# A change to a kernel

A Trainium2 kernel in raw Bass for eight cores. Each change is traced through the code before it is run; then its result is given, and at the end why.

## The inputs

From the reference program:

~~~python
D_MODEL = 1024
BATCH = 4
SEQ = 4096
DEPTH = 1
D_MIX = 2 * D_MODEL
D_POOL = D_MIX // 2
D_MLSTM = D_MIX - D_POOL
POOL_WINDOWS = (2, 4, 8, 16)
N_POOL_GROUPS = len(POOL_WINDOWS)
POOL_GROUP_DIM = D_POOL // N_POOL_GROUPS
N_HEADS = 4
HEAD_DIM = D_MLSTM // N_HEADS
QKV_BLOCK = 4
N_QKV_BLOCKS = D_MLSTM // QKV_BLOCK
CONV_WIDTH = 5
CHUNK = 128
N_DIRS = 2
EPS = 1e-6
NEG_INF = -1e30
def setup_inputs(seed: int = 0) -> dict:
    key = jax.random.key(seed)
    ks = jax.random.split(key, 20)
    nrm = jax.random.normal
    f32 = jnp.float32
    x = nrm(ks[0], (BATCH, SEQ, D_MODEL), f32)
    norm_in_g = 1.0 + 0.1 * nrm(ks[1], (DEPTH, D_MODEL), f32)
    w_in = nrm(ks[2], (DEPTH, D_MODEL, 2 * D_MIX), f32) * D_MODEL ** -0.5
    pool_w = nrm(ks[3], (DEPTH, N_POOL_GROUPS, POOL_GROUP_DIM, POOL_GROUP_DIM), f32) * POOL_GROUP_DIM ** -0.5
    pool_scale = 1.0 + 0.1 * nrm(ks[4], (DEPTH, D_POOL), f32)
    conv_w = nrm(ks[5], (DEPTH, CONV_WIDTH, D_MLSTM), f32) * CONV_WIDTH ** -0.5
    conv_b = 0.01 * nrm(ks[6], (DEPTH, D_MLSTM), f32)
    w_q = nrm(ks[7], (DEPTH, N_QKV_BLOCKS, QKV_BLOCK, QKV_BLOCK), f32) * QKV_BLOCK ** -0.5
    w_k = nrm(ks[8], (DEPTH, N_QKV_BLOCKS, QKV_BLOCK, QKV_BLOCK), f32) * QKV_BLOCK ** -0.5
    w_v = nrm(ks[9], (DEPTH, N_QKV_BLOCKS, QKV_BLOCK, QKV_BLOCK), f32) * QKV_BLOCK ** -0.5
    w_gates = nrm(ks[10], (DEPTH, N_DIRS, 3 * D_MLSTM, 2 * N_HEADS), f32) * (3 * D_MLSTM) ** -0.5
    b_i = 0.1 * nrm(ks[11], (DEPTH, N_DIRS, N_HEADS), f32)
    b_f = jnp.linspace(3.0, 6.0, N_HEADS, dtype=f32) + 0.1 * nrm(ks[12], (DEPTH, N_DIRS, N_HEADS), f32)
    b_gates = jnp.concatenate([b_i, b_f], axis=-1)
    mh_norm_w = 1.0 + 0.1 * nrm(ks[13], (DEPTH, D_MLSTM), f32)
    skip_w = 1.0 + 0.1 * nrm(ks[14], (DEPTH, D_MLSTM), f32)
    w_out = nrm(ks[15], (DEPTH, D_MIX, D_MODEL), f32) * D_MIX ** -0.5
    norm_out_g = 1.0 + 0.1 * nrm(ks[16], (D_MODEL,), f32)
    return {"x": x, "norm_in_g": norm_in_g, "w_in": w_in, "pool_w": pool_w, "pool_scale": pool_scale,
            "conv_w": conv_w, "conv_b": conv_b, "w_q": w_q, "w_k": w_k, "w_v": w_v,
            "w_gates": w_gates, "b_gates": b_gates, "mh_norm_w": mh_norm_w, "skip_w": skip_w,
            "w_out": w_out, "norm_out_g": norm_out_g}
~~~

## The kernel

This version passes the check below. Parts that the changes do not touch are left out, as marked.

~~~python
import numpy as np
import concourse.bass as bass
import concourse.mybir as mybir
from concourse.bass_utils import run_bass_kernel_spmd
F32 = mybir.dt.float32
BF16 = mybir.dt.bfloat16
AF = mybir.ActivationFunctionType
ALU = mybir.AluOpType
D = 1024
SEQ = 4096
NOWN = 2048
EPS = 1e-6
POOL_WINDOWS = (2, 4, 8, 16)
BAND_AT = [0, 130, 262, 398]
BAND_END_AT = [542, 671, 801, 933]
N_BAND = 1072
N_TPE = 9
def merged(*lists):
    placed = []
    for n, elements in enumerate(lists):
        total = sum(w for w, _ in elements) or 1.0
        at = 0.0
        for j, (w, steps) in enumerate(elements):
            placed.append((at / total, n, j, steps))
            at += w
    placed.sort(key=lambda p: p[:3])
    return [s for p in placed for s in p[3]]
def x_list(tiles):
    out = []
    for x in tiles:
        ahead = [("xstat", x + 2)] if x + 2 < 32 and x not in (3, 4) else []
        if x == 5:
            out += [(1.0, [("xstat", 5)]), (1.0, [("xstat", 6)])]
        turn = [("xT", x), ("uTd" if x % 2 else "uTa", x)] if x < N_TPE else [("xtr", x)]
        more = [("xdma", x + 3)] if 5 <= x + 3 < 32 else []
        out.append((1.0, [("xn", x)] + ahead))
        out.append((1.0, turn + more + ([("utst", x // 4)] if x % 4 == 3 and x >= 15 else [])))
    return out
def a_list(b):
    out = [(0.0, [("edge", 0)] if b == 0 else [("halo", b)] + ([("edge", 7)] if b == 7 else []))]
    if b == 0:
        for cc in range(8):
            out.append((2.0, [("mx", 0, cc), ("mxh", cc)]))
            if cc >= 1:
                out.append((1.1, [("conv", 0, cc - 1)]))
        out.append((1.1, [("conv", 0, 7)]))
        return out
    for cc in range(8):
        out.append((1.7, [("mx", b, cc)] + ([("wld", "mz")] if b == 7 and cc == 7 else [])))
    for cc in range(8):
        out.append((1.1, [("conv", b, cc)]))
    if b >= 4:
        out.append((0.0, [("cst", b)]))
        for cc in range(8):
            out.append((0.25, [("q", b, cc)]))
        out.append((0.0, [("qst", b)]))
    return out
def kv_list(T):
    return [(0.5, [("vt", T, 0)]), (0.5, [("vt", T, 1), ("va1", T)] + ([("vrst", T)] if T >= 16 else []))]
def scan_list(d, T, kv=()):
    upd = T != (31 if d == 0 else 16)
    out = [(0.6, [("S", 0, T), ("srst", T), ("ctst", T)])] + list(kv) if d == 0 else []
    def u(h):
        return [("U", d, T, h), ("X", d, T, h)] if upd else []
    def cb(h):
        return [("cb", d, T, h)] if upd else []
    def ev(h):
        return [("hf", T, h)] if d == 0 else [("ho", T, h)]
    out.append((0.8, [("B", d, T, 0)]))
    out.append((1.4, [("dn", d, T, 0)] + u(0)))
    out.append((1.4, ev(0) + ev(1) + cb(0) + u(1)))
    out.append((0.8, cb(1) + [("B", d, T, 1)]))
    out.append((1.4, [("dn", d, T, 1)] + u(2)))
    out.append((1.4, ev(2) + ev(3) + cb(2) + u(3)))
    out.append((0.1, cb(3) + ([("hfst", T)] if d == 0 and T < 30 else [])))
    return out
def b_list(b):
    out = [(2.0, [("ct", T) for T in range(4 * b, 4 * b + 4)] + [("gate", b), ("gb1", b)]), (3.5, [("gexp", b), ("gln", b)])]
    if b < 4:
        out += [(2.0, [("suf", b)]), (0.8, [("gc", b), ("gz", b)]), (1.0, [("gx", b)])]
        for T in range(4 * b, 4 * b + 4):
            out += kv_list(T)
        out.append((0.8, []))
        for h in range(4):
            out.append((1.0, [("UU", b, h), ("X1", b, h)] + ([("cb", 0, 15, h)] if b == 3 else [])))
        return out
    out += [(0.8, [("gc", b), ("gz", b)]), (1.0, [("gx", b)])]
    out += kv_list(4 * b)
    for T in range(4 * b, 4 * b + 4):
        out += scan_list(0, T, kv_list(T + 1) if T % 4 != 3 else ())
        if b == 7 and T < 31:
            out.append((0.0, [("wld", "out", T - 28)]))
    return out
def px_elements(T):
    return [(1.75, [("px", T, 0)]), (1.75, [("px", T, 1)])]
def bulk_list(p):
    first, second = px_elements(2 * p + 1), px_elements(2 * p) if p >= 8 else []
    if p == 15:
        return first + second + [(1.75, [("mz", p, j)]) for j in range(4)]
    out = first + [(1.75, [("pz", p + 1, 0)]), (1.75, [("pz", p + 1, 1)])]
    out += [(0.35, [("band", p + 1, 0)]), (1.75, [("pz", p + 1, 2)]), (0.35, [("band", p + 1, 1)]), (1.75, [("pz", p + 1, 3)])]
    if p == 7:
        return out + [(0.35, [("band", 8, 2)]), (0.35, [("band", 8, 3)])]
    out += [(0.0, ([("wld", "out", 3)] if p == 14 else []) + [("ldu", p - 1)]), (0.35, [("band", p + 1, 2)]), second[0], (0.35, [("band", p + 1, 3)]), second[1]]
    return out + [(1.75, [("mz", p, j)]) for j in range(4)]
def fa_list(T):
    return [(2.5, [("bn", T)]), (2.0, [("rs", T)]), (0.5, [("nm", T)]), (2.5, [("hn", T)]), (0.5, [("sct", T)]),
            (1.5, [("hT", T), ("ymt", T)]), (5.0, [("ym", T)])]
def fb_list(T):
    return [(3.5, [("wo", T, 0), ("oo", T, 0)]), (4.5, [("wo", T, 1), ("oo", T, 1)]), (1.5, [("osq", T)]), (1.0, [("os", T)]),
            (1.0, [("outt", T), ("outst", T)])]
def fold_lists(b):
    if b == 0:
        return [(0.3, [("bdt", i)]) for i in range(32)] + [(0.3, [("fold", cc)]) for cc in range(8)] + [(0.3, [("foldev",)])]
    if b == 1:
        return [(1.5, [("aq", h), ("aqev", h)]) for h in range(2)] + [(0.5, [("ldpw",)])]
    if b == 2:
        return [(1.0, [("pws", g)]) for g in range(4)] + [(1.0, [("pfold", i)]) for i in range(4)]
    if b == 3:
        return [(1.0, [("pfold", i)]) for i in range(4, 16)]
    return []
WEIGHTS_AT = {2: [("wld", "pxT")], 4: [("wld", "pz")]}
def order():
    steps = [("xdma", x) for x in range(5)] + [("cd", 0), ("xstat", 0), ("cd", 1), ("xstat", 1), ("cd", 2)]
    for x in range(5):
        steps += [s for _, e in x_list([x]) for s in e] + {0: [("cd", 3)], 1: [("wld", "mx")], 2: [("cd", 4)]}.get(x, [])
    for b in range(8):
        steps += WEIGHTS_AT.get(b, [])
        steps += merged(a_list(b), b_list(b - 1) if b > 0 else [], x_list([x for x in range(4 * b + 5, 4 * b + 9) if x < 32]),
                        fold_lists(b))
        if b == 7:
            steps += [("ldu", 14)]
    bulk = []
    for p in range(14, 6, -1):
        bulk += bulk_list(p)
    share = sum(w for w, _ in bulk) / 16
    steps += merged(b_list(7), bulk_list(15))
    steps += [("ldx", 30), ("ldx", 29)]
    for T in range(31, 15, -1):
        if T >= 17:
            steps += [("ldc", T - 1), ("ldqv", T - 1)]
        if T == 30:
            steps += [("ldx", 31)]
        if 16 <= T <= 28:
            steps += [("ldx", T)]
        if T == 30:
            steps += [("ldh", 29)]
        if 17 <= T <= 29:
            steps += [("ldh", T - 1)]
        part, w = [], 0.0
        while bulk and (w + bulk[0][0] / 2 <= share * 1.001 or T == 16):
            part.append(bulk.pop(0))
            w += part[-1][0]
        steps += merged(scan_list(1, T) + ([(6.0, [])] if T <= 17 else []), fa_list(T + 1) if T < 31 else [], fb_list(T + 2) if 16 < T < 30 else [], part)
    steps += merged(fa_list(16) + [(3.0, [])], fb_list(18) + fb_list(17)) + [s for _, e in fb_list(16) for s in e]
    return steps
def mm_drain(st):
    kind = st[0]
    return {"xT": ("dve", "uTd") if kind == "xT" and st[1] % 2 else ("act", "uTa"), "mx": ("act", "mx"),
            "conv": ("act", "conv"), "q": ("dve", "q"), "gate": ("dve", "gb1"), "gc": ("act", "gx"), "vt": ("dve", "vt"), "S": ("dve", "SR"), "px": ("act", "px"),
            "pz": ("act", "pz"), "mz": ("act", "mz"), "band": ("dve", "band"), "hT": ("dve", "ymt"), "wo": ("dve", "oo"),
            "aq": ("dve", "aqev"), "pfold": ("act", "pfold")}.get(kind)
class Plan:
    def __init__(self, steps):
        self.steps = steps
        self.nth, self.total = {}, {}
        self.use, self.freed = {}, {"mm": [], "pd": [], "bb": []}
        for st in steps:
            self.total[st[0]] = self.total.get(st[0], 0) + 1
            assert st not in self.nth, st
            self.nth[st] = self.total[st[0]]
            if st[0] == "S":
                self.nth[("SR",) + st[1:]] = self.nth[st]
            kind = st[0]
            if kind == "fold" and st[1] == 0:
                self.take("pd", ("fold",), "dve", ("foldev",))
            elif mm_drain(st):
# ... lines 178 to 181 left out
            elif kind == "U":
                self.take("pd", st, "dve", ("X",) + st[1:])
            elif kind == "B" and st[1] == 0:
                self.take("bb", st, "act", ("hf", st[2], 2 * st[3] + 1))
            elif kind == "B":
                self.take("bb", st, "dve", ("ho", st[2], 2 * st[3] + 1))
    def take(self, ring, st, engine, drain):
        self.use[st] = len(self.freed[ring])
        self.freed[ring].append((engine, drain))
class Lane:
    def __init__(self, name, eng, sems, plan):
        self.name, self.eng, self.sems, self.plan = name, eng, sems, plan
        self.seen = {}
    def wait_ge(self, sem, n):
        if n > self.seen.get(sem, 0):
            self.eng.wait_ge(self.sems[sem], n)
            self.seen[sem] = n
    def after(self, engine, *step):
        self.wait_ge(engine + "_" + step[0], self.plan.nth[step])
class Sems(dict):
    def __init__(self, nc):
        super().__init__()
        self.nc = nc
    def __missing__(self, name):
        self[name] = self.nc.alloc_semaphore(name="s_" + name)
        return self[name]
class K:
    pass
def bank_free(pe, ring, depth, st):
    u = pe.plan.use[st]
    if u >= depth:
        engine, drain = pe.plan.freed[ring][u - depth]
        pe.after(engine, *drain)
def mm(lane, k, *st):
    return k.MM[lane.plan.use[st] % 4]
def build_program():
    nc = bass.Bass("TRN2", target_bir_lowering=False)
    k = K()
    def din(name, shape, dt=F32):
        return nc.dram_tensor(name, shape, dt, kind="ExternalInput").ap()
    k.xl = din("xl", [SEQ, D])
    k.w_in = din("w_in", [D, 4 * D])
    k.w_pxT = din("w_pxT", [D, D])
    k.w_out = din("w_out", [2 * D, D])
    k.pool_w = din("pool_w", [1024, 256])
    k.w4 = din("w4", [128, 32 * 4])
# ... lines 228 to 233 left out
    k.bands = din("bands", [128, N_BAND])
    k.out = nc.dram_tensor("out", [NOWN, D], F32, kind="ExternalOutput").ap()
    def dscr(name, shape, dt):
        return nc.dram_tensor(name, shape, dt, kind="Internal").ap()
# ... lines 238 to 246 left out
    def area(size):
        o = at[0]
        at[0] += (size + 31) // 32 * 32
        return o
    def sb(name, shape, dt, offset):
        return nc.alloc_sbuf_tensor_at("sb_" + name, shape, dt, offset=offset)
    def fresh(name, shape, dt):
        n = 1
        for s in shape[1:]:
            n *= s
        return sb(name, shape, dt, area(n * (4 if dt == F32 else 2)))
    o_wmx = area(16384)
    k.WMX = sb("w_mx", [128, 8, D], BF16, o_wmx)
    k.WMZ = sb("w_mz", [128, 8, D], BF16, o_wmx)
    k.WPX = fresh("w_px", [128, 8, D], BF16)
    k.WPZ = fresh("w_pz", [128, 8, D], BF16)
# ... lines 263 to 265 left out
    k.BND = fresh("bnd", [128, N_BAND], BF16)
# ... lines 267 to 300 left out
    k.PWS = sb("pws", [128, 8, 256], BF16, o_cb + 12288)
    o = area(18944)
    k.G_IN = sb("g_in", [128, D], F32, o)
    k.CD = sb("cd", [128, 40, 128], BF16, o + 4096)
# ... lines 305 to 316 left out
    k.WO = sb("w_out", [128, 16, D], BF16, o)
# ... lines 318 to 331 left out
    k.WPXT = sb("w_pxt", [128, 8, D], BF16, o)
# ... lines 333 to 341 left out
    k.MM = [nc.alloc_psum_tensor(f"ps_mm{i}", [128, 512], F32) for i in range(4)]
    k.BB = nc.alloc_psum_tensor("ps_bb", [128, 2, 512], F32)
    k.PD = nc.alloc_psum_tensor("ps_pd", [128, 2, 512], F32)
# ... lines 345 to 353 left out
    for i in range(3):
        nc.sync.wait_ge(sems[f"outst{i}"], 16 * len([T for T in range(16, 32) if T % 3 == i]))
    return nc
def nth_of(T, ring):
    return len([t for t in range(16, T + 1) if t % ring == T % ring])
def sp_program(sp, k):
    s, e = sp.sems, sp.eng
    for kind, *a in sp.plan.steps:
# ... lines 362 to 384 left out
        elif kind == "utst":
            b = a[0]
            wait_u(sp, 4 * b + 3)
            if b == 3:
                e.dma_start(out=k.UT15_s[:, :, :], in_=k.UT[1][:, :, 384:512]).then_inc(s["utst1"], 16)
            else:
                for i in range(2):
                    e.dma_start(out=k.UT_s[b - 4, :, i, :, :], in_=k.UT[b % 2][:, :, i * 256:(i + 1) * 256]).then_inc(s[f"utst{b % 2}"], 16)
        elif kind == "cst":
            b = a[0]
# ... lines 395 to 402 left out
        elif kind == "ct":
            T = a[0]
# ... lines 405 to 409 left out
            e.dma_start_transpose(out=k.CT[T % 4][:].rearrange("p (c q) -> p c q", q=128),
                                  in_=k.CTB[(T // 4) % 2][:, T % 4, :, :].rearrange("p c q -> p (c q)")).then_inc(s[f"ct{T % 4}"], 16)
        elif kind == "ctst":
            T = a[0]
            sp.wait_ge(f"ct{T % 4}", 16 * (T // 4 + 1))
            e.dma_start(out=k.CT_s[T - 16, :, :], in_=k.CT[T % 4][:]).then_inc(s[f"ctst{T % 4}"], 16)
        elif kind == "srst":
            T = a[0]
            sp.after("dve", "SR", 0, T)
            e.dma_start(out=k.SR_s[T - 16, :, :].rearrange("p (h t) -> p h t", t=128), in_=k.SR[:, :, :]).then_inc(s["srst"], 16)
        elif kind == "vrst":
            T = a[0]
            sp.after("dve", "vt", T, 1)
            sp.after("pool", "va1", T)
            e.dma_start(out=k.VAR_s[T - 16, :, :].rearrange("p (h e) -> p h e", e=257),
                        in_=k.VAR[T % 2][:, :, :]).then_inc(s[f"vrst{T % 2}"], 16)
        elif kind == "hfst":
            T = a[0]
# ... lines 428 to 434 left out
        elif kind == "ldu":
# ... lines 436 to 444 left out
            if p == 7:
                sp.wait_ge("utst1", 16)
                e.dma_start(out=k.UTP[1][:, :, 128:256], in_=k.UT15_s[:, :, :]).then_inc(s["ldu1"], 16)
            else:
                b = p // 2
                sp.wait_ge(f"utst{b % 2}", {4: 32, 5: 48, 6: 64, 7: 80}[b])
                e.dma_start(out=k.UTP[p % 2][:, :, :], in_=k.UT_s[b - 4, :, p % 2, :, :]).then_inc(s[f"ldu{p % 2}"], 16)
        elif kind == "ldc":
            T = a[0]
# ... lines 454 to 462 left out
        elif kind == "ldqv":
            T = a[0]
# ... lines 465 to 472 left out
            if T <= 29:
                sp.after("pe", "U", 1, T + 2, 3)
            sp.wait_ge(f"vrst{T % 2}", 16 * nth_of(T, 2))
            e.dma_start(out=k.VA3[T % 2][:, :, :], in_=k.VAR_s[T - 16, :, :].rearrange("p (h e) -> p h e", e=257)).then_inc(s[f"ldqv{T % 2}"], 16)
            sp.after("pe", "vt", 31, 1)
            sp.after("dve", "xn", 31)
            sp.wait_ge(f"ctst{T % 4}", 16 * (T // 4 - 3))
            e.dma_start(out=k.CT3[T % 2][:], in_=k.CT_s[T - 16, :, :]).then_inc(s[f"ldqv{T % 2}"], 16)
            sp.wait_ge("srst", 16 * (T - 15))
            e.dma_start(out=k.ST[T % 2][:, :, :], in_=k.SR_s[T - 16, :, :].rearrange("p (h t) -> p h t", t=128)).then_inc(s[f"ldqv{T % 2}"], 16)
        elif kind == "ldh":
            T = a[0]
# ... lines 485 to 494 left out
        elif kind == "ldx":
            T = a[0]
# ... lines 497 to 502 left out
            elif T == 29:
                sp.after("pe", "vt", 31, 1)
                sp.after("pe", "gate", 7)
                sp.after("pe", "conv", 7, 7)
            else:
                sp.wait_ge(f"outst{T % 3}", 16 * ldx_nth(T + 3))
            e.dma_start(out=k.OO[T % 3][:], in_=k.xl[T * 128:(T + 1) * 128, :]).then_inc(s[f"ldx{T % 3}"], 16)
        elif kind == "outst":
            T = a[0]
            sp.after("dve", "outt", T)
            e.dma_start(out=k.out[(T - 16) * 128:(T - 15) * 128, :], in_=k.OO[T % 3][:]).then_inc(s[f"outst{T % 3}"], 16)
def ct_free(lane, T):
    if T < 20:
        lane.after("pe", "UU", T // 4 - 1 if T < 16 else 3, 3)
    else:
        lane.after("pe", "U", 0, T - 4, 3)
        lane.wait_ge(f"ctst{T % 4}", 16 * ((T - 4) // 4 - 3))
def c_of(lane, k, T):
    if T == 31:
        lane.after("act", "conv", 7, 7)
        return k.CTB[1][:, 3, :, :]
    lane.wait_ge(f"ldc{T % 3}", 16 * (ldx_nth(T) - (1 if T % 3 == 1 else 0)))
    return k.C3[T % 3]
def qv_of(lane, k, T):
    if T == 31:
        lane.after("dve", "q", 7, 7)
        lane.after("dve", "vt", 31, 1)
        lane.after("pool", "va1", 31)
        lane.after("dve", "SR", 0, 31)
        lane.wait_ge("ct3", 128)
        return k.QTB[1][:, 3, :, :], k.VAR[1], k.CT[3], k.SR
    lane.wait_ge(f"ldqv{T % 2}", 64 * ((31 - T) // 2 + (1 - T % 2)))
    return k.Q3[T % 2], k.VA3[T % 2], k.CT3[T % 2], k.ST[T % 2]
def ldx_nth(T):
    return len([t for t in range(T, 32) if t % 3 == T % 3])
def xt_of(x):
    return x if x in (3, 4) else x % 3
def xt_nth(x):
    return len([t for t in range(x + 1) if xt_of(t) == xt_of(x)])
def wait_turned(lane, x):
    if x < N_TPE:
        lane.after(*(("dve", "uTd", x) if x % 2 else ("act", "uTa", x)))
    else:
        lane.wait_ge(f"tr{x % 2}", 16 * sum(2 if t % 4 == 0 else 1 for t in range(N_TPE + (x - N_TPE) % 2, x + 1, 2)))
def wait_u(lane, x):
    wait_turned(lane, x)
    if x >= 1:
        wait_turned(lane, x - 1)
def pool_program(pool, k):
    s, e = pool.sems, pool.eng
    w_in_v = k.w_in.rearrange("(kc p) c -> p kc c", p=128)
    e.dma_start(out=k.IDB[:], in_=k.ident[:, :], max_dma_last_dim=4096).then_inc(s["c_idb"], 16)
    load_w_mx(pool, k, w_in_v, 0)
    e.memset(k.MH[:], -0.5).then_inc(s["pool_mh"], 1)
    e.memset(k.SUF[:, 3, :], 0.0).then_inc(s["pool_suf3"], 1)
    pool.wait_ge("pool_mh", 1)
    for kind, *a in pool.plan.steps:
        if kind == "xstat":
            x = a[0]
            c = (x % 4) * 4
            pool.after("act", "xstat", x)
            if x >= 4:
                pool.after("dve", "xn", x - 4)
            e.tensor_scalar_add(out=k.SSR[:, c + 1:c + 2], in0=k.SSR[:, c:c + 1], scalar1=EPS).then_inc(s["pool_xms"], 1)
            pool.wait_ge("pool_xms", x + 1)
            e.tensor_tensor(out=k.SSR[:, c + 2:c + 3], in0=k.SSR[:, c + 1:c + 2], in1=k.MH[:, 0:1],
                            op=ALU.pow).then_inc(s["pool_xstat"], 1)
        elif kind == "cd":
            j = a[0]
            pool.wait_ge("c_idb", 16)
# ... lines 573 to 575 left out
        elif kind == "edge":
            if a[0] == 0:
                e.memset(k.MXT[0][:, :, 0:2], 0.0).then_inc(s["pool_edge"], 1)
            else:
                pool.after("pe", "conv", 5, 7)
                pool.after("pe", "gate", 5)
                pool.after("pe", "vt", 23, 1)
                e.memset(k.MXT[1][:, :, 514:516], 0.0).then_inc(s["pool_edge"], 1)
        elif kind == "halo":
            b = a[0]
            pool.after("act", "mx", b - 1, 7)
            if b >= 2:
                pool.after("pe", "conv", b - 2, 7)
                pool.after("pe", "gate", b - 2)
                pool.after("pe", "vt", 4 * (b - 2) + 3, 1)
            e.tensor_copy(out=k.MXT[b % 2][:, :, 0:4], in_=k.MXT[(b - 1) % 2][:, :, 512:516]).then_inc(s["pool_halo"], 1)
        elif kind == "suf":
            b = a[0]
            n = 2 * b
            pool.after("act", "gln", b)
            pool.wait_ge("pool_suf3", 1)
            e.tensor_copy(out=k.SUF[:, 2, :], in_=k.SPL[:, 3, 0:4])
# ... lines 598 to 602 left out
        elif kind == "va1":
            T = a[0]
# ... lines 605 to 611 left out
                pool.after("act", "gx", T // 4)
                vaf_free(pool, T)
                var_free(pool, T)
                e.tensor_copy(out=k.VAF[i][:, :, 256:257], in_=k.GA[:, T - 16, 0:4].unsqueeze(2))
                e.tensor_copy(out=k.VAR[T % 2][:, :, 256:257], in_=k.GA[:, T - 16, 4:8].unsqueeze(2)).then_inc(s["pool_va1"], 1)
        elif kind == "wld":
            if a[0] == "mx":
                pool.wait_ge("xt3", 16)
                load_w_mx(pool, k, w_in_v, 1)
                pool.wait_ge("xt4", 16)
                load_w_mx(pool, k, w_in_v, 2)
                load_w_mx(pool, k, w_in_v, 3)
            elif a[0] == "pxT":
                e.dma_start(out=k.WPXT[:, :, :], in_=k.w_pxT.rearrange("(k p) d -> p k d", p=128),
                            max_dma_last_dim=4096).then_inc(s["c_wpxt"], 16)
            elif a[0] == "pz":
                e.dma_start(out=k.WPZ[:, :, :], in_=w_in_v[:, :, D:2 * D], max_dma_last_dim=4096).then_inc(s["c_wpz"], 16)
                e.dma_start(out=k.BND[:], in_=k.bands[:, :], max_dma_last_dim=4096).then_inc(s["c_bnd"], 16)
            elif a[0] == "mz":
                pool.after("pe", "mx", 7, 7)
                e.dma_start(out=k.WMZ[:, :, :], in_=w_in_v[:, :, 3 * D:4 * D], max_dma_last_dim=4096).then_inc(s["c_wmz"], 16)
            else:
                w_out_v = k.w_out.rearrange("(k p) d -> p k d", p=128)
                part = a[1]
                if part == 0:
                    wait_u(pool, 31)
                    pool.after("dve", "xn", 31)
                elif part == 2:
                    pool.wait_ge("utst0", 64)
                elif part == 3:
                    pool.wait_ge("utst1", 80)
                    pool.after("pe", "pz", 15, 3)
                    pool.after("pe", "mz", 15, 3)
                if part < 3:
                    pool.after("pe", "S", 0, 28 + part)
                k0, k1 = ((12, 16), (9, 12), (0, 4), (4, 9))[part]
                e.dma_start(out=k.WO[:, k0:k1, :], in_=w_out_v[:, k0:k1, :], max_dma_last_dim=4096).then_inc(s["c_wo"], 16)
        elif kind == "rs":
            T = a[0]
            pool.after("dve", "bn", T)
            if T < 31:
                pool.after("act", "hn", T + 1)
            n = 31 - T
            e.tensor_scalar_add(out=k.RS[:, 0:4], in0=k.MV[:, :, 1], scalar1=EPS).then_inc(s["pool_rs1"], 1)
            pool.wait_ge("pool_rs1", n + 1)
            e.tensor_tensor(out=k.RS[:, 4:8], in0=k.RS[:, 0:4], in1=k.MH[:, 0:4], op=ALU.pow).then_inc(s["pool_rs"], 1)
        elif kind == "sct":
            T = a[0]
            c = c_of(pool, k, T)
# ... lines 661 to 664 left out
        elif kind == "ym":
            T = a[0]
# ... lines 667 to 670 left out
            pool.wait_ge("pool_tadd", 32 - T)
            pool.after("act", "mz", p, 3)
            if T <= 29:
                pool.after("pe", "wo", T + 2, 1)
# ... lines 675 to 678 left out
        elif kind == "os":
            T = a[0]
# ... lines 681 to 687 left out
            e.tensor_tensor(out=k.SS[:, 2:3], in0=k.SS[:, 1:2], in1=k.MH[:, 0:1], op=ALU.pow).then_inc(s["pool_os"], 1)
def load_w_mx(pool, k, w_in_v, j):
    pool.eng.dma_start(out=k.WMX[:, :, j * 256:(j + 1) * 256], in_=w_in_v[:, :, 2 * D + j * 256:2 * D + (j + 1) * 256],
                       max_dma_last_dim=4096).then_inc(pool.sems[f"c_wmx{j}"], 16)
def vaf_free(lane, T):
    if 4 <= T < 20:
        lane.after("pe", "UU", T // 4 - 1 if T < 16 else 3, 3)
    elif T >= 20:
        lane.after("pe", "B", 0, T - 4, 1)
        lane.after("pe", "U", 0, T - 4, 3)
def var_free(lane, T):
    if T >= 18:
        lane.wait_ge(f"vrst{T % 2}", 16 * nth_of(T - 2, 2))
    else:
        lane.after("pe", "gc", 3)
        lane.after("pe", "pfold", 15)
def act_program(act, k):
    s, e = act.sems, act.eng
    for kind, *a in act.plan.steps:
        if kind == "xstat":
            x = a[0]
            c = (x % 4) * 4
            act.wait_ge(f"xt{xt_of(x)}", 16 * xt_nth(x))
            if x >= 4:
                act.after("pool", "xstat", x - 4)
            if x >= 1:
                act.after("act", "xstat", x - 1)
            e.activation(out=k.JUNK[:], in_=k.XT[xt_of(x)][:], func=AF.Square, scale=1.0 / 32, accum_out=k.SSR[:, c:c + 1]).then_inc(s["act_xstat"], 1)
        elif kind == "uTa":
# ... lines 717 to 721 left out
            op = e.activation(out=k.UT[b % 2][:, :, i * 128:(i + 1) * 128], in_=src, func=AF.Copy)
            if x >= 4 and i == 0:
                op = e.activation(out=k.UT[(b - 1) % 2][:, :, 512:514], in_=src[:, :, 0:2], func=AF.Copy)
            op.then_inc(s["act_uTa"], 1)
        elif kind == "mxh":
            cc = a[0]
            act.after("pe", "mxh", cc)
            e.activation(out=k.MXT[0][:, cc, 2:4], in_=k.BB[:, cc % 2, 0:2], func=AF.Copy).then_inc(s["act_mxh"], 1)
        elif kind == "mx":
            b, cc = a
            act.after("pe", "mx", b, cc)
            if b >= 2:
                act.after("pe", "conv", b - 2, 7)
                act.after("pe", "gate", b - 2)
                act.after("pe", "vt", 4 * (b - 2) + 3, 1)
                act.after("pool", "halo", b - 1)
            n = 510 if b == 7 else 512
            e.activation(out=k.MXT[b % 2][:, cc, 4:4 + n], in_=mm(act, k, kind, *a)[:, 0:n], func=AF.Copy).then_inc(s["act_mx"], 1)
        elif kind == "conv":
            b, cc = a
            act.after("pe", "conv", b, cc)
            act.wait_ge("c_sm", 16)
            if b >= 2:
# ... lines 745 to 759 left out
        elif kind == "gx":
            b = a[0]
            GP = mm(act, k, "gc", b)
# ... lines 763 to 837 left out
        elif kind == "hn":
            T = a[0]
# ... lines 840 to 848 left out
        elif kind == "osq":
            T = a[0]
# ... lines 851 to 855 left out
def wait_ut_free(lane, x):
    b = x // 4
    if b == 2:
        lane.after("pe", "mxh", 7)
    elif b > 2:
        lane.after("pe", "mx", b - 2, 7)
    if b >= 5:
        lane.wait_ge(f"utst{b % 2}", {5: 16, 6: 32, 7: 48}[b])
def dve_program(dve, k):
    s, e = dve.sems, dve.eng
    for kind, *a in dve.plan.steps:
# ... lines 867 to 920 left out
            e.tensor_tensor(out=k.ZG[:, :, :], in0=mm(dve, k, "gate", b)[:, 0:64].rearrange("p (t g) -> p t g", g=16),
                            in1=k.GBIAS.unsqueeze(1).broadcast_to([128, 4, 16]), op=ALU.add).then_inc(s["dve_gb1"], 1)
        elif kind == "gz":
            b = a[0]
            GP = mm(dve, k, "gc", b)
# ... lines 926 to 1005 left out
        elif kind == "ho":
            T, h = a
            HF = k.HF3[(31 - T) % 3]
# ... lines 1009 to 1015 left out
        elif kind == "bn":
            T = a[0]
            HF = k.HF3[(31 - T) % 3]
# ... lines 1019 to 1028 left out
        elif kind == "nm":
            T = a[0]
# ... lines 1031 to 1033 left out
        elif kind == "ymt":
            T = a[0]
# ... lines 1036 to 1063 left out
        elif kind == "outt":
            T = a[0]
# ... lines 1066 to 1071 left out
def ypt_of(p):
    return (15 - p) % 3
def u_of(lane, k, p):
    if p == 15:
        wait_u(lane, 31)
        return k.UT[1][:, :, 256:512]
    lane.wait_ge(f"ldu{p % 2}", 16 * ((15 - p) // 2 + (1 if p % 2 == 0 else 0)))
    return k.UTP[p % 2]
def pe_program(pe, k):
    s, e = pe.sems, pe.eng
    for st in pe.plan.steps:
        kind, a = st[0], st[1:]
        if st in pe.plan.use and kind not in ("UU", "U", "B"):
# ... lines 1085 to 1145 left out
        elif kind == "gc":
# ... lines 1147 to 1155 left out
            else:
                e.matmul(ps[:, 0:16], lhsT=k.LF, rhs=k.SPL[:, :, 0:4], start=True, stop=True)
                e.matmul(ps[:, 16:32], lhsT=k.LR, rhs=k.SPL[:, :, 4:8], start=True, stop=True)
                e.matmul(ps[:, 32:64], lhsT=k.ONES, rhs=k.SPL[:, :, :], start=True, stop=True).then_inc(s["pe_gc"], 1)
        elif kind == "vt":
            T, half = a
            b, i = T // 4, T % 4
            pe.after("act", "mx", b, 7)
            if b == 0:
                pe.after("act", "mxh", 7)
# ... lines 1166 to 1174 left out
        elif kind == "UU":
            b, h = a
            bank_free(pe, "pd" if h % 2 == 0 else "bb", 1, st)
            pair = k.PD if h % 2 == 0 else k.BB
            pe.after("dve", "vt", 4 * b + 3, 1)
            for i in range(4):
                pe.wait_ge(f"ct{i}", 16 * (b + 1))
            pe.after("pool", "va1", 4 * b + 3)
            for i in range(4):
                for dc in range(2):
# ... lines 1185 to 1187 left out
        elif kind == "S":
            d, T = a
            b, i = T // 4, T % 4
            pe.after("act", "conv", b, 7)
            pe.after("dve", "q", b, 7)
            c, q = k.CTB[b % 2][:, i, :, :], k.QTB[b % 2][:, i, :, :]
# ... lines 1194 to 1198 left out
        elif kind == "B":
            d, T, j = a
            b, i = T // 4, T % 4
            bank_free(pe, "bb", 1, st)
            inter = not (d == 1 and T == 31)
            before = T - 1 if d == 0 else T + 1
            if inter:
                pe.after("act", "cb", d, before, 2 * j + 1)
            if d == 0:
                pe.after("dve", "vt", T, 1)
                pe.after("pool", "va1", T)
                pe.after("dve", "S", d, T)
                va, q, sc = k.VAF[T % 4], k.QTB[b % 2][:, i, :, :], k.ST[T % 2]
            else:
                q, va, _, sc = qv_of(pe, k, T)
            for h in (2 * j, 2 * j + 1):
                op = e.matmul(k.BB[:, h % 2, 0:257], lhsT=sc[:, h, :], rhs=va[:, h, :], start=True, stop=not inter)
                if inter:
                    for dc in range(2):
                        op = e.matmul(k.BB[:, h % 2, 0:257], lhsT=q[:, 2 * h + dc, :], rhs=k.CB[before % 2][h][:, dc, :], start=False, stop=(dc == 1))
            op.then_inc(s["pe_B"], 1)
        elif kind == "U":
            d, T, h = a
            bank_free(pe, "pd", 1, st)
            if d == 0:
                pe.after("dve", "vt", T, 1)
                pe.after("pool", "va1", T)
                pe.wait_ge(f"ct{T % 4}", 16 * (T // 4 + 1))
                ct, va = k.CT[T % 4], k.VAF[T % 4]
            else:
                _, va, ct, _ = qv_of(pe, k, T)
            for dc in range(2):
                op = e.matmul(k.PD[:, dc, 0:257], lhsT=ct[:, h * 256 + dc * 128:h * 256 + (dc + 1) * 128], rhs=va[:, h, :], start=True, stop=True)
            op.then_inc(s["pe_U"], 1)
        elif kind == "fold":
# ... lines 1234 to 1240 left out
                     start=True, stop=True).then_inc(s["pe_fold"], 1)
        elif kind == "aq":
            h = a[0]
            pe.after("dve", "bdt", 31)
            ps = mm(pe, k, *st)
            for c4 in range(4):
                cc = 4 * h + c4
                op = e.matmul(ps[:, c4 * 128:(c4 + 1) * 128], lhsT=k.BDT[:, cc, :], rhs=k.BDT[:, 8 + cc, :], start=True, stop=True)
            op.then_inc(s["pe_aq"], 1)
        elif kind == "pfold":
            i = a[0]
            dt, half = i // 2, i % 2
            pe.wait_ge("c_wpxt", 16)
            pe.after("dve", "pws", 3)
            ps = mm(pe, k, *st)
            for g in (2 * half, 2 * half + 1):
                for k2 in range(2):
                    op = e.matmul(ps[:, (g % 2) * 256:(g % 2 + 1) * 256], lhsT=k.WPXT[:, 2 * g + k2, dt * 128:(dt + 1) * 128],
                                  rhs=k.PWS[:, 2 * g + k2, :], start=(k2 == 0), stop=(k2 == 1))
            op.then_inc(s["pe_pfold"], 1)
        elif kind == "px":
            T, half = a
            u = u_of(pe, k, T // 2)
            pe.after("act", "pfold", 15)
            ps = mm(pe, k, *st)
            for kc in range(8):
                op = e.matmul(ps[:], lhsT=u[:, kc, (T % 2) * 128:(T % 2 + 1) * 128], rhs=k.WPX[:, kc, half * 512:(half + 1) * 512],
                              start=(kc == 0), stop=(kc == 7))
            op.then_inc(s["pe_px"], 1)
        elif kind in ("pz", "mz"):
            p, j = a
            u = u_of(pe, k, p)
            pe.wait_ge("c_w" + kind, 16)
            w = k.WPZ if kind == "pz" else k.WMZ
            ps = mm(pe, k, *st)
            for c2 in range(2):
                cc = 2 * j + c2
                for kc in range(8):
                    op = e.matmul(ps[:, c2 * 256:(c2 + 1) * 256], lhsT=w[:, kc, cc * 128:(cc + 1) * 128], rhs=u[:, kc, :],
                                  start=(kc == 0), stop=(kc == 7))
            op.then_inc(s["pe_" + kind], 1)
        elif kind == "band":
            p, j = a
            pe.wait_ge("c_bnd", 16)
            pe.after("act", "px", 2 * p - 1, 1)
            ps = mm(pe, k, *st)
            hw = POOL_WINDOWS[j] // 2
            at, end = BAND_AT[j], BAND_END_AT[j]
            for c2 in range(2):
                cc = 2 * j + c2
                o = c2 * 256
                def part(t, lo, hi, col):
                    return e.matmul(ps[:, o + lo:o + hi], lhsT=k.PX[t % 5][:, cc * 128:(cc + 1) * 128], rhs=k.BND[:, col:col + hi - lo],
                                    start=(c2 == 0 and t == 2 * p), stop=(c2 == 1 and t == 2 * p - 1), skip_group_check=True)
                part(2 * p, 0, 128 + hw, at + hw)
                if p == 15:
                    part(31, 128 - hw, 256, end)
                else:
                    part(2 * p + 1, 128 - hw, 256, at)
                    part(2 * p + 2, 256 - hw, 256, at)
                op = part(2 * p - 1, 0, hw, at + 128 + hw)
            op.then_inc(s["pe_band"], 1)
        elif kind == "hT":
            T = a[0]
            pe.after("act", "hn", T)
            ps = mm(pe, k, *st).bitcast(BF16)
            for cc in range(8):
                op = e.transpose(ps[:, cc * 128:(cc + 1) * 128], k.HN[:, cc * 128:(cc + 1) * 128], k.IDB[:])
            op.then_inc(s["pe_hT"], 1)
        elif kind == "wo":
            T, half = a
            p, t = T // 2, (T % 2) * 128
            pe.wait_ge("c_wo", 64)
            pe.after("dve", "band", p, 3)
            ps = mm(pe, k, *st)
            for kk in range(16):
                if kk == 8:
                    pe.after("pool", "ym", T)
                lhs = k.YPT[ypt_of(p)][:, kk, t:t + 128] if kk < 8 else k.YM[T % 2][:, kk - 8, :]
                op = e.matmul(ps[:], lhsT=lhs, rhs=k.WO[:, kk, half * 512:(half + 1) * 512], start=(kk == 0), stop=(kk == 15))
            op.then_inc(s["pe_wo"], 1)
def _bands(flip):
    o = np.zeros((128, N_BAND), np.float32)
    for g, w in enumerate(POOL_WINDOWS):
        left = (w - 1) // 2
# ... lines 1326 to 1340 left out
def _pvec(v):
    return np.ascontiguousarray(np.asarray(v, np.float32).reshape(-1, 128).T)
_CACHE = {}
def _prep_inputs(x, norm_in_g, w_in, pool_w, pool_scale, conv_w, conv_b, w_q, w_k, w_v, w_gates, b_gates,
                 mh_norm_w, skip_w, w_out, norm_out_g):
    f = lambda a: np.ascontiguousarray(np.asarray(a, np.float32))
    x = f(x)
    w_in0, w_out0, pool_w0 = f(w_in)[0], f(w_out)[0], f(pool_w)[0].reshape(1024, 256)
    w_pxT = np.ascontiguousarray(w_in0[:, 0:D].T)
    conv_w0, w_g, b_g = f(conv_w)[0], f(w_gates)[0], f(b_gates)[0]
    w4 = np.zeros((128, 32, 4), np.float32)
# ... lines 1352 to 1358 left out
    bcast = np.concatenate([np.tile(v[None, :], (128, 1)) for v in (f(norm_in_g)[0], f(norm_out_g), f(pool_scale)[0])], 1)
    maps = []
    for core in range(8):
# ... lines 1362 to 1370 left out
        small = np.concatenate([_pvec(f(conv_b)[0]), _pvec(f(mh_norm_w)[0]), _pvec(f(skip_w)[0]), _pvec(cw.reshape(-1)),
                                np.tile(bias16[None, :], (128, 1))], 1)
        maps.append({
            "xl": np.ascontiguousarray(xl), "w_in": w_in0, "w_pxT": w_pxT, "w_out": w_out0, "pool_w": pool_w0,
            "w4": np.ascontiguousarray(w4.reshape(128, 128)), "wg": wg_h, "small": np.ascontiguousarray(small), "bmask": bmask,
            "bcast": np.ascontiguousarray(bcast), "cst": cst, "ident": np.eye(128, dtype=np.float32), "bands": _bands(flip),
        })
    return maps
def kernel(**inputs):
    if "nc" not in _CACHE:
        _CACHE["nc"] = build_program()
    nc = _CACHE["nc"]
# ... lines 1383 to 1394 left out
~~~

## The check

Each version is built for the chip and then run in the instruction-level simulator with its race detector on. The run must end, and the outputs must be finite and agree with the reference within bounds. A version can fail by a data race, a semaphore race, a deadlock, NaN or inf, wrong values, a read of memory that it has not written, or a refusal by the build. The simulator fills memory that was never written with NaN and refuses most reads of bytes that still belong to an earlier tile. The race detector takes semaphore waits and drains, with what follows from them, as order. Queue order serves between TensorE's matmuls and transposes, except in the row-tile case below; on another engine it does not order a compute instruction's write after an earlier compute instruction's read, whatever the distance. It also counts as data races, when nothing orders them, two engines on one PSUM bank and 32-partition quadrant, reads included; two matmuls from different row tiles of one tiling mode into one bank and quadrant; and two Pool instructions in which different Q7 cores both read or both write the same 16 partitions, the cores being counted from each operand's start partition. A wait on an engine's compute instruction covers its earlier compute instructions. Most reads of SBUF or PSUM bytes last written under another tensor's name are refused, padding included.

## Change 1, to the kernel above

~~~diff
--- before.py
+++ after.py
@@ -28,14 +28,26 @@
 def x_list(tiles):
     out = []
     for x in tiles:
-        ahead = [("xstat", x + 2)] if x + 2 < 32 and x not in (3, 4) else []
-        if x == 5:
-            out += [(1.0, [("xstat", 5)]), (1.0, [("xstat", 6)])]
         turn = [("xT", x), ("uTd" if x % 2 else "uTa", x)] if x < N_TPE else [("xtr", x)]
-        more = [("xdma", x + 3)] if 5 <= x + 3 < 32 else []
-        out.append((1.0, [("xn", x)] + ahead))
-        out.append((1.0, turn + more + ([("utst", x // 4)] if x % 4 == 3 and x >= 15 else [])))
+        out.append((1.0, ([("xstat", 5)] if x == 5 else []) + [("xn", x)] + ([("xdma", x + 3)] if 5 <= x + 3 < 32 else [])))
+        ahead = [("xstat", x + 1)] if x + 1 < 32 and x != 4 else []
+        out.append((1.0, turn + ahead + ([("utst", x // 4)] if x % 4 == 3 and x >= 15 else [])))
     return out
+def pace(name, i):
+    if name == "px":
+        return ("mx", 1 + i // 4, 1 + 2 * (i % 4))
+    if name == "pz":
+        return ("mx", 3 + i // 4, 1 + 2 * (i % 4))
+    if name == "mz":
+        return ("conv", 7, i)
+    return ("U", 0, 28 + i // 4, i % 4)
+WO_ROWS = (12, 13, 14, 15, 9, 10, 11, 0, 1, 2, 3)
+def paced(steps, names):
+    behind = {}
+    for name, n in names:
+        for i in range(n):
+            behind.setdefault(pace(name, i), []).append(("wld", name, i))
+    return [s for st in steps for s in [st] + behind.get(st, [])]
 def a_list(b):
     out = [(0.0, [("edge", 0)] if b == 0 else [("halo", b)] + ([("edge", 7)] if b == 7 else []))]
     if b == 0:
@@ -46,7 +58,7 @@
         out.append((1.1, [("conv", 0, 7)]))
         return out
     for cc in range(8):
-        out.append((1.7, [("mx", b, cc)] + ([("wld", "mz")] if b == 7 and cc == 7 else [])))
+        out.append((1.7, [("mx", b, cc)]))
     for cc in range(8):
         out.append((1.1, [("conv", b, cc)]))
     if b >= 4:
@@ -56,7 +68,7 @@
         out.append((0.0, [("qst", b)]))
     return out
 def kv_list(T):
-    return [(0.5, [("vt", T, 0)]), (0.5, [("vt", T, 1), ("va1", T)] + ([("vrst", T)] if T >= 16 else []))]
+    return [(0.5, ([("ct", T)] if T < 16 else []) + [("vt", T, 0)]), (0.5, [("vt", T, 1), ("va1", T)] + ([("vrst", T)] if T >= 16 else []))]
 def scan_list(d, T, kv=()):
     upd = T != (31 if d == 0 else 16)
     out = [(0.6, [("S", 0, T), ("srst", T), ("ctst", T)])] + list(kv) if d == 0 else []
@@ -75,7 +87,7 @@
     out.append((0.1, cb(3) + ([("hfst", T)] if d == 0 and T < 30 else [])))
     return out
 def b_list(b):
-    out = [(2.0, [("ct", T) for T in range(4 * b, 4 * b + 4)] + [("gate", b), ("gb1", b)]), (3.5, [("gexp", b), ("gln", b)])]
+    out = [(2.0, ([("ct", T) for T in range(4 * b, 4 * b + 4)] if b >= 4 else []) + [("gate", b), ("gb1", b)]), (3.5, [("gexp", b), ("gln", b)])]
     if b < 4:
         out += [(2.0, [("suf", b)]), (0.8, [("gc", b), ("gz", b)]), (1.0, [("gx", b)])]
         for T in range(4 * b, 4 * b + 4):
@@ -88,8 +100,6 @@
     out += kv_list(4 * b)
     for T in range(4 * b, 4 * b + 4):
         out += scan_list(0, T, kv_list(T + 1) if T % 4 != 3 else ())
-        if b == 7 and T < 31:
-            out.append((0.0, [("wld", "out", T - 28)]))
     return out
 def px_elements(T):
     return [(1.75, [("px", T, 0)]), (1.75, [("px", T, 1)])]
@@ -101,7 +111,7 @@
     out += [(0.35, [("band", p + 1, 0)]), (1.75, [("pz", p + 1, 2)]), (0.35, [("band", p + 1, 1)]), (1.75, [("pz", p + 1, 3)])]
     if p == 7:
         return out + [(0.35, [("band", 8, 2)]), (0.35, [("band", 8, 3)])]
-    out += [(0.0, ([("wld", "out", 3)] if p == 14 else []) + [("ldu", p - 1)]), (0.35, [("band", p + 1, 2)]), second[0], (0.35, [("band", p + 1, 3)]), second[1]]
+    out += [(0.0, [("ldu", p - 1)]), (0.35, [("band", p + 1, 2)]), second[0], (0.35, [("band", p + 1, 3)]), second[1]]
     return out + [(1.75, [("mz", p, j)]) for j in range(4)]
 def fa_list(T):
     return [(2.5, [("bn", T)]), (2.0, [("rs", T)]), (0.5, [("nm", T)]), (2.5, [("hn", T)]), (0.5, [("sct", T)]),
@@ -115,17 +125,15 @@
     if b == 1:
         return [(1.5, [("aq", h), ("aqev", h)]) for h in range(2)] + [(0.5, [("ldpw",)])]
     if b == 2:
-        return [(1.0, [("pws", g)]) for g in range(4)] + [(1.0, [("pfold", i)]) for i in range(4)]
+        return [(1.0, [("pws", g)]) for g in range(4)]
     if b == 3:
-        return [(1.0, [("pfold", i)]) for i in range(4, 16)]
+        return [(1.0, [("pfold", i)]) for i in range(16)]
     return []
-WEIGHTS_AT = {2: [("wld", "pxT")], 4: [("wld", "pz")]}
 def order():
-    steps = [("xdma", x) for x in range(5)] + [("cd", 0), ("xstat", 0), ("cd", 1), ("xstat", 1), ("cd", 2)]
+    steps = [("xdma", x) for x in range(5)] + [("cd", 0), ("xstat", 0), ("cd", 1)]
     for x in range(5):
-        steps += [s for _, e in x_list([x]) for s in e] + {0: [("cd", 3)], 1: [("wld", "mx")], 2: [("cd", 4)]}.get(x, [])
+        steps += [s for _, e in x_list([x]) for s in e] + {0: [("cd", 2)], 1: [("cd", 3)], 2: [("wld", "mx"), ("cd", 4)]}.get(x, [])
     for b in range(8):
-        steps += WEIGHTS_AT.get(b, [])
         steps += merged(a_list(b), b_list(b - 1) if b > 0 else [], x_list([x for x in range(4 * b + 5, 4 * b + 9) if x < 32]),
                         fold_lists(b))
         if b == 7:
@@ -135,6 +143,7 @@
         bulk += bulk_list(p)
     share = sum(w for w, _ in bulk) / 16
     steps += merged(b_list(7), bulk_list(15))
+    steps = paced(steps, (("px", 8), ("pz", 8), ("mz", 8), ("out", len(WO_ROWS)))) + [("wld", "wo2")]
     steps += [("ldx", 30), ("ldx", 29)]
     for T in range(31, 15, -1):
         if T >= 17:
@@ -551,6 +560,7 @@
 def pool_program(pool, k):
     s, e = pool.sems, pool.eng
     w_in_v = k.w_in.rearrange("(kc p) c -> p kc c", p=128)
+    w_out_v = k.w_out.rearrange("(k p) d -> p k d", p=128)
     e.dma_start(out=k.IDB[:], in_=k.ident[:, :], max_dma_last_dim=4096).then_inc(s["c_idb"], 16)
     load_w_mx(pool, k, w_in_v, 0)
     e.memset(k.MH[:], -0.5).then_inc(s["pool_mh"], 1)
@@ -621,31 +631,30 @@
                 pool.wait_ge("xt4", 16)
                 load_w_mx(pool, k, w_in_v, 2)
                 load_w_mx(pool, k, w_in_v, 3)
-            elif a[0] == "pxT":
-                e.dma_start(out=k.WPXT[:, :, :], in_=k.w_pxT.rearrange("(k p) d -> p k d", p=128),
-                            max_dma_last_dim=4096).then_inc(s["c_wpxt"], 16)
-            elif a[0] == "pz":
-                e.dma_start(out=k.WPZ[:, :, :], in_=w_in_v[:, :, D:2 * D], max_dma_last_dim=4096).then_inc(s["c_wpz"], 16)
-                e.dma_start(out=k.BND[:], in_=k.bands[:, :], max_dma_last_dim=4096).then_inc(s["c_bnd"], 16)
-            elif a[0] == "mz":
-                pool.after("pe", "mx", 7, 7)
-                e.dma_start(out=k.WMZ[:, :, :], in_=w_in_v[:, :, 3 * D:4 * D], max_dma_last_dim=4096).then_inc(s["c_wmz"], 16)
-            else:
-                w_out_v = k.w_out.rearrange("(k p) d -> p k d", p=128)
-                part = a[1]
-                if part == 0:
+            elif a[0] == "wo2":
+                pool.wait_ge("utst1", 80)
+                pool.after("pe", "pz", 15, 3)
+                pool.after("pe", "mz", 15, 3)
+                e.dma_start(out=k.WO[:, 4:9, :], in_=w_out_v[:, 4:9, :], max_dma_last_dim=4096).then_inc(s["c_wo"], 16)
+            else:
+                name, i = a
+                pool.after("pe", *pace(name, i))
+                if name == "px":
+                    e.dma_start(out=k.WPXT[:, i, :], in_=k.w_pxT[i * 128:(i + 1) * 128, :], max_dma_last_dim=4096).then_inc(s["c_wpxt"], 16)
+                elif name == "pz":
+                    if i == 0:
+                        e.dma_start(out=k.BND[:], in_=k.bands[:, :], max_dma_last_dim=4096).then_inc(s["c_bnd"], 16)
+                    e.dma_start(out=k.WPZ[:, i, :], in_=w_in_v[:, i, D:2 * D], max_dma_last_dim=4096).then_inc(s["c_wpz"], 16)
+                elif name == "mz":
+                    pool.after("pe", "mx", 7, 7)
+                    e.dma_start(out=k.WMZ[:, i, :], in_=w_in_v[:, i, 3 * D:4 * D], max_dma_last_dim=4096).then_inc(s["c_wmz"], 16)
+                else:
+                    row = WO_ROWS[i]
                     wait_u(pool, 31)
                     pool.after("dve", "xn", 31)
-                elif part == 2:
-                    pool.wait_ge("utst0", 64)
-                elif part == 3:
-                    pool.wait_ge("utst1", 80)
-                    pool.after("pe", "pz", 15, 3)
-                    pool.after("pe", "mz", 15, 3)
-                if part < 3:
-                    pool.after("pe", "S", 0, 28 + part)
-                k0, k1 = ((12, 16), (9, 12), (0, 4), (4, 9))[part]
-                e.dma_start(out=k.WO[:, k0:k1, :], in_=w_out_v[:, k0:k1, :], max_dma_last_dim=4096).then_inc(s["c_wo"], 16)
+                    if row < 4:
+                        pool.wait_ge("utst0", 64)
+                    e.dma_start(out=k.WO[:, row, :], in_=w_out_v[:, row, :], max_dma_last_dim=4096).then_inc(s["c_wo"], 16)
         elif kind == "rs":
             T = a[0]
             pool.after("dve", "bn", T)
@@ -1250,7 +1259,7 @@
         elif kind == "pfold":
             i = a[0]
             dt, half = i // 2, i % 2
-            pe.wait_ge("c_wpxt", 16)
+            pe.wait_ge("c_wpxt", 128)
             pe.after("dve", "pws", 3)
             ps = mm(pe, k, *st)
             for g in (2 * half, 2 * half + 1):
@@ -1270,7 +1279,7 @@
         elif kind in ("pz", "mz"):
             p, j = a
             u = u_of(pe, k, p)
-            pe.wait_ge("c_w" + kind, 16)
+            pe.wait_ge("c_w" + kind, 128)
             w = k.WPZ if kind == "pz" else k.WMZ
             ps = mm(pe, k, *st)
             for c2 in range(2):
@@ -1310,7 +1319,7 @@
         elif kind == "wo":
             T, half = a
             p, t = T // 2, (T % 2) * 128
-            pe.wait_ge("c_wo", 64)
+            pe.wait_ge("c_wo", 16 * (len(WO_ROWS) + 1))
             pe.after("dve", "band", p, 3)
             ps = mm(pe, k, *st)
             for kk in range(16):
~~~

### Trace

1. The hunks in order.
 - `x_list`: `xstat` runs one tile ahead instead of two, and `xdma` x+3 sits directly behind `xn` x (XT, SSR).
 - New `pace`, `WO_ROWS`, `paced`: weight loads row by row behind PE steps.
 - `a_list`: the `wld mz` step goes.
 - `kv_list`, `b_list`: `ct` for T < 16 moves next to `vt` (CT, `ct0..3`); the `wld out` steps go.
 - `bulk_list`: `wld out 3` goes.
 - `fold_lists`: all 16 `pfold` in block 3 (MM ring).
 - `order`: shorter prologue, `wld mx` one tile later, `paced(...)` plus `("wld", "wo2")` before the `ldx` steps.
 - `pool_program`: the new loads into WPXT, BND, WPZ, WMZ, WO.
 - PE waits: `c_wpxt`, `c_wpz`, `c_wmz` at 128, `c_wo` at 192.

2. Does every `xstat` appear once, before its `xn`? The prologue gives 0. x=0..3 give 1..4, x=4 gives none, x=5 gives 5 ahead of `xn` 5 and then 6, and x=30 gives 31. That is 0..31 in rising order, so the counts in `pool_xms` (`x + 1`) hold. SSR columns repeat every 4 tiles: Pool waits `dve xn x-4` and Act waits `pool xstat x-4`, both earlier steps. Closed.

3. XT reuse: `xdma` 5 at x=2 takes slot 2, 6 at x=3 takes slot 0, 7 at x=4 takes slot 1, and 8 at x=5 takes slot 2 after tile 5. Each follows `xn` of the slot's previous tile in step order. The waits of `xdma` lie in left-out lines 362 to 384; the previous reader is still issued earlier, so no wait there can point forward because of the move. `wld mx` waits `xt3` and `xt4`, whose DMAs are the first five steps of SP.

4. `ct` for T < 16: block 0 issues ct 0 before vt 0, through ct 3 before vt 3; then `UU` 0 waits `ct{i}` ≥ 16*(b+1) = 16. Block 3 needs 64 and has four issues per semaphore by then. `ct_free` for T=4 waits `UU` 0,3, which `b_list(0)` placed a block earlier. Does CTB get overwritten first? The ct steps of block b-2 are merged with `a_list(b-1)`, ahead of `conv` b. The exact wait of `conv` is in lines 745 to 759, left out. For T ≥ 16, `kv_list` emits none and `b_list` keeps four, so no step is doubled and the assert in `Plan` holds. The transposes and `xtr` stay on SP, one stream.

5. MM ring with 16 `pfold` in block 3: could PE run four uses past `gc` 2 before `gx` 2 and stall Act? `b_list(2)` totals 18.1, with `gc` at 7.5/18.1 = 0.414 and `gx` at 8.3/18.1 = 0.459. In that gap of 0.044 fits at most one `pfold` (spacing 0.0625) and one `mx` (spacing 0.076). Tiles from 9 on use no `xT`. At most two uses come between, and depth is 4. Closed.

6. Do the pace targets exist?
 - px: i=0 gives `mx` 1,1, i=7 gives `mx` 2,7.
 - pz: i=0 gives `mx` 3,1, i=7 gives `mx` 4,7.
 - mz: `conv` 7,0..7.
 - out: i=0..10 give `U` 0,28,0 to `U` 0,30,2; `upd` is false only for T=31, so all are steps.
 Each load sits behind its target, so Pool waits backward only.

7. Semaphore totals: 8 rows × 16 = 128 for `c_wpxt`, `c_wpz` and `c_wmz`. `c_wo`: 11 single rows plus `wo2` is 12 × 16 = 192 = `16 * (len(WO_ROWS) + 1)`. Rows 12–15, 9–11, 0–3 and 4–8 make all 16. Several DMAs share one semaphore, where the Trainium skill (DMA: Bandwidth & Descriptors) warns that an intermediate value does not show which bytes landed; every wait here is for the full total. `c_bnd` still gets one 16. Casting from F32 to BF16 is issued from GpSimd, as that page demands. `k.w_pxT[i*128:...]` is the same data as the former `(k p) d` view at k=i.

8. Memory under the new loads. WMZ aliases WMX: `pool.after("pe", "mx", 7, 7)` remains, and in `a_list(7)` all `mx` precede `conv`. WPZ and BND are `fresh`, so nothing earlier owns them. WPXT sits at a shared offset (lines 318 to 341 left out). The old load had no wait of its own and ran at block 2; the first row now runs after `pe mx 1,1`, which on PE's in-order queue is behind every block 0 matmul, `fold` included. Could a block 1 reader such as `aq` share the bytes? The former load waited for no `aq`, and no printed wait of Pool names it, so the printed lines show no such conflict. The later tenant, QTB, waits `pfold` 15 in DVE's `q` step.

9. WO rows. Rows 12–15 and 9–11 keep `wait_u(pool, 31)` and `xn` 31, and `U` 0,28,0 and `U` 0,29,0 follow the former `S` 28 and 29 on PE. Row 0 (i=7) waits `U` 0,29,3 and no longer `S` 0,30. Was that wait needed? Rows 0–3 take `utst0` ≥ 64, four DMAs of blocks 4 and 6, which points to UT[0]; its `mx` 6 reads ended long before. `S` 0,30 reads CTB and QTB. UT is 8448 bytes, so UT[0] could spill 256 bytes into row 4, but `wo2` follows the `utst0` wait on Pool.

10. `wo2` waits `pe pz 15,3`, yet `pz` 15 belongs to `bulk_list(14)`, issued after `wo2` in step order: a forward wait. Is there a cycle? The bulk weighs 7×22.4 + 11.9 = 168.7, share 10.54. For T=31 the part takes px 29 (3.5), pz 15,0–1 (7.0), band (7.35), pz 15,2 (9.1), band (9.45), then pz 15,3 as 9.45+0.875 = 10.33 ≤ 10.55. So pz 15,3 is in T=31.

11. What does Pool owe PE before that? T=31 has no `fa_list` and no `fb_list`; the Pool kinds are `xstat`, `cd`, `edge`, `halo`, `suf`, `va1`, `wld`, `rs`, `sct`, `ym`, `os`. None stands in `scan_list(1, 31)` or the bulk. PE needs `va1` 31 (earlier), `ct3` at 128 (SP, `ct` 31), `ldu` 14 (SP, end of block 7), `c_wpz`, `c_bnd` and Act/DVE drains. The first later Pool step is `rs` 31 in T=30. PE reaches pz 15,3 without Pool, so the forward wait is met. `wo` first runs for T=31 in the T=29 merge, after `c_wo` can reach 192.

12. Weighing: no certain fault. The riskiest new access is `wo2`; its wait on `pz` 15,3 both guards UT[1] and is reachable because T=31 holds no Pool step. What remains is WPXT's earlier load over left-out aliases. The forecast is a pass.

Verdict before the run: it passes the check (chance of passing: 77 in 100).

### Result

The version passed the check. It also gave the right result on a Trainium2 chip.

## Why change 1 passed

A near version deadlocked:

~~~text
DeadlockException: Deadlock detected!
simulate(): machine quiescent with 5 timeline(s) still parked — deadlock:
  Core 0: PE waits for PL, PL waits for PE.
  Core 0: PE is stuck at I-5634 (EventSemaphore, just before kernel.py:1267): s_c_wpxt (Sem186) is 112 and must be >= 128. PL I-932 (DMACopy, kernel.py:643) would add 16, but comes 1 instruction after I-931, where PL is stuck.
  Core 0: PL is stuck at I-931 (EventSemaphore, just before kernel.py:643): s_pe_mx (Sem123) is 23 and must be >= 24. PE I-5653 (Matmult, kernel.py:1119) would add 1, but comes 19 instructions after I-5634, where PE is stuck; 40 more instructions would add to it.
[cut]
~~~

From that version to this one:

~~~diff
--- before.py
+++ after.py
@@ -126,7 +126,7 @@
         return [(1.5, [("aq", h), ("aqev", h)]) for h in range(2)] + [(0.5, [("ldpw",)])]
     if b == 2:
-        return [(1.0, [("pws", g)]) for g in range(4)] + [(1.0, [("pfold", i)]) for i in range(4)]
+        return [(1.0, [("pws", g)]) for g in range(4)]
     if b == 3:
-        return [(1.0, [("pfold", i)]) for i in range(4, 16)]
+        return [(1.0, [("pfold", i)]) for i in range(16)]
     return []
 def order():
~~~

The place most easily broken is the new PE wait in `pfold`: `pe.wait_ge("c_wpxt", 128)`. It needs all eight rows of WPXT. Pool issues row 7 only after `pace("px", 7)`, which is `mx` 2,7, the 24th `mx`. So every `pfold` must stand behind `mx` 2,7 on PE. The line that ensures this is `return [(1.0, [("pfold", i)]) for i in range(16)]` under `b == 3`: the merge for block 2, with all its `mx`, is complete before the first `pfold`.

The near version kept four `pfold` in block 2. There `merged` puts `pfold` 0 at 4/8 = 0.5, `mx` 2,6 at 10.2/22.4 = 0.455 and `mx` 2,7 at 11.9/22.4 = 0.531. The message shows exactly this: `s_c_wpxt` is 112 (seven rows) and must be 128, while Pool is held because `s_pe_mx` is 23 and must be 24, and PE's next `mx` comes 19 instructions after the stuck wait. The deciding rule comes from the code and the message: an engine's stream stops at an unmet wait, so an increment that depends on a later instruction of that stream never comes.

The trace in hindsight. The forecast was right, but the deciding relation was never tested. Step 6 found `mx` 2,7 and step 7 the total of 128; step 5 looked at the sixteen `pfold` in block 3 only for the MM ring, and no step asked whether `pfold` 0 follows `mx` 2,7. Step 12 names `wo2` instead.

False: step 8, "behind every block 0 matmul". `UU` 0 stands in `b_list(0)`, merged at b = 1, at 14.1/18.1 = 0.78, after `mx` 1,1 at 0.076; the words hold only for the merge at b = 0.

Steps 3, 4, 8 and 9 lean on left-out lines (SP loads, conv waits, buffer placement, the UT shape), and step 11 on Pool kinds partly left out. The pass settles the WPXT doubt and the forward wait of `wo2` for this version.

To carry over. When one load is cut into pieces that each wait for a consumer engine's progress, find the last piece's trigger and check that, in that engine's stream, it precedes the first instruction waiting for the full total.
